# A change to a kernel

A Trainium2 kernel in raw Bass. Each change is traced through the code before it is run; then its result is given, and at the end why.

## The inputs

From the reference program:

~~~python
D_MODEL = 2048
BATCH = 1
SEQ = 512
DEPTH = 1
HG_HEADS = 8
HG_HEAD_DIM = 128
HG_WIDTH = HG_HEADS * HG_HEAD_DIM
ML_HEADS = 4
ML_QK_DIM = 128
ML_V_DIM = 256
ML_QK_WIDTH = ML_HEADS * ML_QK_DIM
ML_V_WIDTH = ML_HEADS * ML_V_DIM
ML_CONV = 4
CHUNK = 64
D_FF = 5632
FFN_CONV = 3
EPS = 1e-6
SPLIT_SIZES = (HG_WIDTH, HG_WIDTH, HG_WIDTH, HG_WIDTH, 2 * ML_QK_WIDTH, ML_V_WIDTH, ML_V_WIDTH, ML_HEADS, ML_HEADS, D_MODEL, D_MODEL)
IN_WIDTH = sum(SPLIT_SIZES)
FG_OFFSET = sum(SPLIT_SIZES[:8])
kernel_name = "hybrid_hgrn2_mlstm_convffn_block"
_drawn_inputs = setup_inputs
def setup_inputs(seed: int = 0) -> dict:
    key = jax.random.key(seed)
    ks = jax.random.split(key, 24)
    f32 = jnp.float32
    def nrm(k, shape, scale):
        return jax.random.normal(k, shape, f32) * scale
    def gains(k, shape):
        return 1.0 + nrm(k, shape, 0.05)
    b_in = nrm(ks[6], (DEPTH, IN_WIDTH), 0.02)
    b_in = b_in.at[:, FG_OFFSET:FG_OFFSET + ML_HEADS].add(jnp.linspace(3.0, 6.0, ML_HEADS, dtype=f32))
    return {
        "x": nrm(ks[0], (BATCH, SEQ, D_MODEL), 1.0),
        "norm_mix_pre": gains(ks[1], (DEPTH, D_MODEL)),
        "norm_mix_post": gains(ks[2], (DEPTH, D_MODEL)),
        "norm_ffn_pre": gains(ks[3], (DEPTH, D_MODEL)),
        "norm_ffn_post": gains(ks[4], (DEPTH, D_MODEL)),
        "w_in": nrm(ks[5], (DEPTH, D_MODEL, IN_WIDTH), D_MODEL ** -0.5),
        "b_in": b_in,
        "hg_lb_logits": nrm(ks[7], (DEPTH + 1, HG_WIDTH), 0.1),
        "hg_norm": gains(ks[8], (DEPTH, HG_WIDTH)),
        "ml_conv_w": nrm(ks[9], (DEPTH, ML_CONV, 2 * ML_QK_WIDTH), ML_CONV ** -0.5),
        "ml_conv_b": nrm(ks[10], (DEPTH, 2 * ML_QK_WIDTH), 0.02),
        "ml_norm": gains(ks[11], (DEPTH, ML_V_WIDTH)),
        "w_up_a": nrm(ks[12], (DEPTH, HG_WIDTH, D_MODEL), HG_WIDTH ** -0.5),
        "w_up_b": nrm(ks[13], (DEPTH, ML_V_WIDTH, D_MODEL), ML_V_WIDTH ** -0.5),
        "w_out": nrm(ks[14], (DEPTH, D_MODEL, D_MODEL), D_MODEL ** -0.5),
        "ffn_w_gate": nrm(ks[15], (DEPTH, D_MODEL, D_FF), D_MODEL ** -0.5),
        "ffn_w_up": nrm(ks[16], (DEPTH, D_MODEL, D_FF), D_MODEL ** -0.5),
        "ffn_conv_w": nrm(ks[17], (DEPTH, FFN_CONV, D_FF), FFN_CONV ** -0.5),
        "ffn_conv_b": nrm(ks[18], (DEPTH, D_FF), 0.02),
        "ffn_w_down": nrm(ks[19], (DEPTH, D_FF, D_MODEL), D_FF ** -0.5),
    }
def setup_inputs(seed=0):
    import zlib
    import numpy as np
    out = dict(_drawn_inputs(seed))
    spreads = {}
    factors = {'hg_lb_logits': 6.629, 'ml_conv_b': 6.63, 'ffn_conv_b': 4.901}
    for name, (base, spread) in spreads.items():
        noise = np.random.default_rng([zlib.crc32(name.encode()), seed]).standard_normal(out[name].shape)
        drawn = base * np.exp(spread * noise) if base else spread * noise
        out[name] = __import__('jax').numpy.asarray(drawn.astype(out[name].dtype))
    for name, factor in factors.items():
        out[name] = (out[name] * factor).astype(out[name].dtype)
    return out
~~~

## The kernel

This version passes the check below. Parts that the changes do not touch are left out, as marked.

~~~python
from contextlib import ExitStack
import concourse.bass as bass
from concourse import mybir
ALU = mybir.AluOpType
ACT = mybir.ActivationFunctionType
AX = mybir.AxisListType
F32 = mybir.dt.float32
F32R = mybir.dt.float32r
ds = bass.ds
P = 128
D = 2048
T = 512
KT = D // P
# ... lines 14 to 19 left out
FG = 4
EPS = 1e-6
# ... lines 22 to 60 left out
LAST = FF_STEPS - 1
PAIRS = 4
HALF = KT // 2
TH = T // 2
# ... lines 65 to 93 left out
PLACES, HI_PLACES, NCELLS = (11, 0, 5, 1, 3, 13, 10, 7, 12, 2, 14, 9), (6, 4, 8), 12
# ... lines 95 to 121 left out
STAGES = 3
# ... lines 123 to 140 left out
def build(nc, x, norm_mix_pre, norm_mix_post, norm_ffn_pre, norm_ffn_post, w_in, b_in, hg_lb_logits, hg_norm,
# ... lines 142 to 144 left out
    out_d = out.rearrange("b t d -> (b t) d")
# ... lines 146 to 154 left out
    x1_d = nc.dram_tensor("x1_rows", (P, D), F32).ap()
    products_d = nc.dram_tensor("down_products", (7, 2, P, 2, 512), F32).ap()
    with ExitStack() as ctx:
# ... lines 158 to 177 left out
            cells = over.enter_context(nc.sbuf_tensor("cells", [P, 12, HALF * P], F32))
# ... lines 179 to 216 left out
        n_x = ar(0, 2 * D).rearrange("p (s d) -> p s d", s=2)
        n_gain = ar(16, D)
        n_xn = ar(24, 2 * D).rearrange("p (s d) -> p s d", s=2)
        n_junk = ar(40, D)
# ... lines 221 to 229 left out
        CHUNK_ROWS = (slice(0, CHUNK), slice(CHUNK, P))
# ... lines 231 to 262 left out
        x1 = ar(0, TT * D).rearrange("p (n d) -> p n d", n=TT)
        g_pre2 = ar(32, D)
        x_rows = ar(40, TT * D).rearrange("p (n d) -> p n d", n=TT)
        g_post = ar(72, D)
        junk2 = ar(80, D)
        hl = hl_flat[:, :].rearrange("p (h j r t) -> p h j r t", h=2, j=KT, r=2)
        h_of = {G1: hl_flat[:, 0:4096], G2: hl_flat[:, 4096:8192], G3: hl_flat[:, 8192:12288], G7: hl_flat[:, 12288:16384],
                G5: h_t1[:, :], G6: h_t2[:, :], G4: h_t4[:, :]}
        h_of = {q: t.rearrange("p (j r t) -> p j r t", j=HALF, r=2) for q, t in h_of.items()}
        D2_ = D // 2
        LEFT, RIGHT = slice(0, D2_), slice(D2_, D)
        rows_t3 = ar(32, 2 * D2_).rearrange("p (n d) -> p n d", n=2)
        Q = HALF * P
        op_hi, op_lo = ([op_ring[:, s, part, :] for s in range(3)] + [op_3[:, part * Q:(part + 1) * Q]] for part in range(2))
        op_sum = [sum_ring[:, s, 1, :] for s in range(3)] + [ar(68, Q)]
        SUM1, SUM2 = quads[:, 5, :], quads[:, 4, :]
        places = [cells[:, s, :] for s in range(12)] + [ar(60 + 4 * s, Q) for s in range(3)]
        places_parts = [cell_parts[:, s, :] for s in range(12)] + [more_parts[:, s * Q:(s + 1) * Q] for s in range(3)]
        cell_rows, cell_lo = ([t[s] for s in PLACES] for t in (places, places_parts))
        hi_cells = [places_parts[s] for s in HI_PLACES]
        early_rows, early_lo = ({q: t[:, 12288 + Q * k:12288 + Q * (k + 1)] for k, q in enumerate((G1, G2))} for t in (h_rows, hl_flat))
        tail_raw, tail_lo, tail_hi = ([t[:, q * Q:(q + 1) * Q] for t in ts for q in range(4)] for ts in (
            (h_rows[:, 0:4096], ar(16, 4096)), (hl_flat[:, 0:4096], h_t2), (h_t1, hl_flat[:, 4096:8192])))
        act_rows = ar(48, 6 * T).rearrange("p (r n t) -> p r n t", r=6, n=2)
        act_lo = act_rows_parts[:, :].rearrange("p (r n t) -> p r n t", r=6, n=2)
        act_hi = act_parts[:, :].rearrange("p (s n t) -> p s n t", s=2, n=2)
        AR11, AR21, AR12, AR22, AR5, AR6 = range(6)
        ACT_ROW = {D5: AR21, D6: AR5, D3: AR6, D4: AR22, D2: AR12, D7: AR5, D1: AR6}
        ACT_HI = {D5: 0, D6: 1, D3: 0, D4: 1, D2: 0, D7: 1, D1: 0}
        a0 = 72 * KB
        ff_pad = arena[:, a0:a0 + 2 * (T + 2)].rearrange("p (s t) -> p s t", s=2)
        a0 += 2 * (T + 2)
        ff_x = arena[:, a0:a0 + 3 * T].rearrange("p (s t) -> p s t", s=3)
        X1, X2, X3 = range(3)
        a0 += 3 * T
        stage = arena[:, a0:a0 + STAGES * T].rearrange("p (s t) -> p s t", s=STAGES)
        a0 += STAGES * T
        assert a0 == 88 * KB + 4 and a0 + 4 * KB <= ARENA
        STAGE_FIRST, STAGE_STEP = (3, 2, 3), (10, 9, 9)
        acc = [h_rows[:, 12288 + D * n:12288 + D * (n + 1)] for n in range(2)] + [h_rows[:, 8192 + D * n:8192 + D * (n + 1)] for n in range(2)]
        JOIN_CELLS = ((1, 2, 6), (0, 10, 7))
# ... lines 304 to 310 stand in the diff
        gbias = small[:, 72:73]
        cols = small[:, 128:176].rearrange("p (n k c) -> p n k c", n=TT, k=3)
        ss = small[:, 176:192]
        ms = small[:, 192:200]
        rstd = small[:, 200:208]
        neg_half = small[:, 208:216]
        dec = small[:, 216:232].rearrange("p (h c) -> p h c", c=2)
        den = small[:, 232:240]
        ones_col = small[:, 240:242]
        decm = small[:, 250:254]
        ss2 = small[:, 260:264]
        ps = ctx.enter_context(nc.psum_tensor("ps", [P, 8, 512], F32))
        def bank2(b, h):
            return ps[:, b:b + 2, :].rearrange("p b c -> p (b c)").rearrange("p (h c) -> p h c", h=h)
        hT_, hA_, hO_ = bank2(0, HG_H), bank2(2, HG_H), bank2(4, HG_H)
        mX = [ps[:, h, 0:ML_AUG] for h in range(ML_H)]
        HALF_V = ML_D // 2
        mN = [[(ps[:, 4 + h, 0:ML_AUG], slice(0, ML_AUG))] for h in range(2)]
        mN += [[(ps[:, 6, HALF_V * h:HALF_V * (h + 1)], slice(0, HALF_V)),
                (ps[:, 4 + h, ML_AUG:ML_AUG + HALF_V + 1], slice(HALF_V, ML_AUG))] for h in range(2)]
        mDEN = ps[:, 4:6, ML_D:ML_D + HALF_V + 2:HALF_V + 1].rearrange("p b c -> p c b")
        mN_low = ps[:, 4:6, 0:ML_D]
        mN_high = [ps[:, 6, 0:ML_D].rearrange("p (h c) -> p h c", h=2), ps[:, 4:6, ML_AUG:ML_AUG + HALF_V]]
        ML_BANK = 7
        mKQ = ps[:, 0, :].rearrange("p (h c) -> p h c", h=ML_H)
        mKT = ps[:, 1, :].rearrange("p (h c) -> p h c", h=ML_H)
        mM = ps[:, 2, :].rearrange("p (h c) -> p h c", h=ML_H)
        mR = ps[:, 3, :].rearrange("p (h c) -> p h c", h=ML_H)
        mOT = bank2(4, 8)
        raw_loaded = [sem(f"raw_loaded{s}") for s in range(RING)]
        hi_ready = sem("hi_ready")
        lo_ready = sem("lo_ready")
        unit_done = sem("unit_done")
        cm_evac = sem("cm_evac")
        x_loaded = [sem(f"x_loaded{s}") for s in range(2)]
        gain_loaded = sem("gain_loaded")
# ... lines 347 to 373 left out
        read_back = [sem(f"read_back{s}") for s in range(4)]
# ... lines 375 to 404 left out
        dn_evac, tail_done, down_evac = sem("dn_evac"), sem("tail_done"), sem("down_evac")
        acc_added = [sem(f"acc_added{n}") for n in range(STAGES)]
        acc_joined = sem("acc_joined")
        z_gain_loaded = sem("z_gain_loaded")
        fin_squares, fin_ms_ready, fin_rstd_ready, fin_gain_dve, fin_done_dve, out_stored = (sem(n) for n in ("fin_squares", "fin_ms_ready", "fin_rstd_ready", "fin_gain_dve", "fin_done_dve", "out_stored"))
# ... lines 410 to 456 left out
                engine.wait_ge(op_done, done(i + step, x, q))
        def copied(i, p, q):
            if isinstance(i, int) and i == 0 and p < 2:
                return IN_SUMS + COPIES_OPENING.index((p, q)) + 1
            return IN_SUMS + 4 * (PAIRS * i + p) + (G1, G5, G6, G4).index(q) + 1
        def added(i, p, q):
            order = FOLD_OPENING if opening(i, p) else FOLD_ORDER[p]
            return IN_PARTS + 3 * (PAIRS * i + p) + order.index(q) + 1
        def folded(i, p, q):
            order = FOLD_OPENING if opening(i, p) else FOLD_ORDER[p]
            return IN_FOLDS + 4 * (PAIRS * i + p) + order.index(q) + 1
        def tile_ends(i, p):
            return G2 if p == 0 and not opening(i, p) else G3
        def bank_of(p, q):
            return {G5: 6, G3: 6, G2: 7}.get(q, 4 + p % 2)
        def source_of(x, q):
            return (x, {G1: A11, G2: A12, G4: A22, G5: S1, G6: S2, G3: S4, G7: A21,
                        D5: B12Y, D6: V2, D3: B22Y, D4: V2, D2: B21Y, D7: B22X, D1: B11X}[q])
        def sum_of(x, q):
            return (x, {G5: S1, G6: S2, G3: S4, G7: S3, D5: V1, D6: V2, D4: V4, D7: V3}[q])
        def lo_of(i, x, q):
            if q == G1 and not early(i, x, q):
                return (x, LO1)
            if q == G2 and (x == 1 and not early(i, x, q) or opening(i, x)):
                return (x, LO2)
            return (x, LO6) if q == D6 else None
        def down_index(i, b, q):
            return len(DOWNS) * i - DOWN_X + DOWNS.index((b, q))
        def act_index(i, q):
            return 7 * i - 5 + ACT_ORDER.index(q) + 1
        def act_sum_index(i, s):
            return 4 * i - 3 + ACT_SUMS.index(s) + 1
        ACT_END = 7 * LAST
        TAIL_SIGNALS = ((0, 2), (1, 2), (2, 3), (5, 1), (6, 2), (7, 1), (9, 1), (11, 2))
        def all_added(s):
            return 16 * (STAGE_FIRST[s] + STAGE_STEP[s] * (LAST - 1) + (7, 7, 6)[s])
# ... lines 493 to 499 stand in the diff
            def load(u, s, src):
                sp.wait_ge(lo_ready, u + 1)
                j, n = src.shape[1], src.shape[2]
                sp.dma_start(raw[:, s, :].rearrange("p (j n) -> p j n", j=j), src).then_inc(raw_loaded[s], 16)
                assert j * n == U
            def columns(first, units, w, c0, width=P):
                with sp.Fori(0, units // 2) as i:
                    for s in range(2):
                        load(first + 2 * i + s, s, w[:, :, ds(c0 + width * (2 * i + s), width)])
            def blocks(first, n, w, c0):
                with sp.Fori(0, n) as i:
                    for q in range(4):
                        load(first + 4 * i + q, q % 2, w[:, 4 * q:4 * q + 4, ds(c0 + 512 * i, 512)])
            def load_x(t):
                sp.wait_ge(xn_ready, t + 1)
                sp.dma_start(n_x[:, t % 2, :], x_d[t * P:(t + 1) * P, :]).then_inc(x_loaded[t % 2], 16)
            def load_i(i, q):
                load(U_I + 4 * i + q, q % 2, w_in_d[:, 4 * q:4 * q + 4, C_I + 512 * i:C_I + 512 * i + 512])
            sp.dma_start(gain_rows[0:P:32, :], norm_mix_pre.rearrange("l (r c) -> (l r) c", r=4)).then_inc(gain_loaded, 16)
            sp.dma_start(n_x[:, 0, 0:D // 2], x_d[0:P, 0:D // 2]).then_inc(x_first, 16)
            sp.dma_start(n_x[:, 0, D // 2:D], x_d[0:P, D // 2:D]).then_inc(x_loaded[0], 16)
            load_i(0, 0)
            load_x(1)
            load_i(0, 1)
            load_x(2)
            load_x(3)
            for i in range(2):
                for q in range(4):
                    if i or q > 1:
                        load_i(i, q)
            def load_in_quads(r):
                g, pair = group_of(r)
                c = GROUP_COLUMNS[g] + 2 * P * pair
                for part, n, k, sums, lo in ((A22, 1, 1, 1, P4), (A11, 0, 0, 3, P1), (A21, 1, 0, 3, None), (A12, 0, 1, 4, P2)):
                    if r:
                        sp.wait_ge(weights_summed, 4 * (r - 1) + sums)
# ... lines 536 to 539 left out
                    src = w_in_d[:, HALF * k:HALF * (k + 1), c + P * n:c + P * n + P]
                    sp.dma_start(quads[:, part, :].rearrange("p (j n) -> p j n", j=HALF), src).then_inc(quad_landed[part], 16)
# ... lines 542 to 554 left out
            sp.dma_start(f_all, proj_d[W_F, :, :, :].rearrange("m p t -> p m t")).then_inc(read_back[0], 16)
# ... lines 556 to 558 left out
            sp.dma_start(q_all, proj_d[W_Q, :, :, :].rearrange("m p t -> p m t")).then_inc(read_back[1], 16)
# ... lines 560 to 562 left out
            sp.dma_start(v_hg, v_d.rearrange("n p c -> p n c")).then_inc(read_back[2], 16)
# ... lines 564 to 575 left out
            def load_quad(i, p, part):
                w = w_gate_d if p % 2 == 0 else w_up_d
                n, k = {A22: (1, 1), A21: (1, 0), A11: (0, 0), A12: (0, 1)}[part]
                src = w[:, HALF * k:HALF * (k + 1), (FG * i + 2 * (p // 2) + n) * P:(FG * i + 2 * (p // 2) + n + 1) * P]
                sem_, count = landed(i, (p, part))
                sp.dma_start(cell_rows[cell_of(i, (p, part))].rearrange("p (j n) -> p j n", j=HALF), src).then_inc(sem_, 16)
            def load_down(i, b, part):
                group = i if part in (B11X, B12X, B22X) else i - 1
                f = FG * group + (0 if part in (B11Y, B12Y, B11X, B12X) else 2)
                c = 512 * b + (0 if part in (B11Y, B21Y, B11X) else D // 2)
                src = w_down_d[:, f:f + 2, c:c + 512]
                sem_, count = landed(i, (b, part))
                sp.dma_start(cell_rows[CELLS[b, part]].rearrange("p (j n) -> p j n", j=2), src).then_inc(sem_, 16)
            def store_x1(n):
                sp.wait_ge(x1_ready, n + 1)
                to = out_d[n * P:(n + 1) * P, :] if n < TT - 1 else x1_d
# ... lines 592 to 606 left out
            for k, q in enumerate((G1, G2)):
                sp.dma_start(early_rows[q].rearrange("p (j n) -> p j n", j=HALF), w_up_d[:, HALF * k:HALF * (k + 1), 0:P])\
                    .then_inc(read_back[3], 16)
# ... lines 610 to 694 left out
                load_down(i + 1, 0, B22Y)
            for i in range(FF_STEPS):
                step_loads(i)
            def gone(p, q):
                sp.wait_ge(op_done, done(LAST, p, q))
            def fetch_tail(group, d):
                src = w_down_d[:, FG * LAST + 2 * group:FG * LAST + 2 * group + 2, 512 * d:512 * d + 512]
                sp.dma_start(tail_raw[4 * group + d].rearrange("p (j n) -> p j n", j=2), src).then_inc(tail_landed(group, d)[0], 16)
            def product_back(n, q, to):
                sp.dma_start(to, products_d[q - D1, n, :, :, :].rearrange("p b c -> p (b c)")).then_inc(read_back[n], 16)
            gone(2, G7)
            for s in range(STAGES):
                sp.wait_ge(acc_added[s], all_added(s))
            product_back(0, D1, joined_parts[0][0])
            product_back(0, D6, joined_parts[0][1])
            product_back(0, D5, joined_parts[0][2])
            gone(2, G4)
            product_back(1, D1, joined_parts[1][0])
            gone(3, G1)
            for d in range(4):
                fetch_tail(0, d)
            gone(3, G5)
            product_back(1, D5, joined_parts[1][2])
            gone(3, G6)
            for d in range(4):
                fetch_tail(1, d)
            gone(3, G7)
            for n in range(2):
                product_back(n, D2, acc[n][:, LEFT])
                product_back(n, D3, acc[n][:, RIGHT])
            product_back(1, D6, joined_parts[1][1])
            gone(3, G3)
            for n in range(2):
                product_back(n, D4, acc[2 + n][:, LEFT])
                product_back(n, D7, acc[2 + n][:, RIGHT])
            gone(3, G4)
# ... lines 731 to 738 stand in the diff
        @block.tensor
        def _(pe):
            pe.sem_inc(unit_done, RING)
            pe.sem_inc(turned, 8)
            for credit in (hg_scores_done, hg_out_done, ml_scores_done):
                pe.sem_inc(credit, 1)
            def split_ready(u, part):
                if part == 0:
                    pe.wait_ge(hi_ready, u + 1)
                else:
                    pe.wait_ge(lo_ready, u + 1 + RING)
            def cm_unit(u, n, s, b0=6, k_hi=h_hi, k_lo=h_lo):
                pe.wait_ge(cm_evac, n + 1)
                w = [t[:, s, :].rearrange("p (j n) -> p j n", j=KT) for t in (w_hi, w_lo)]
                split_ready(u, 0)
                for k in (k_hi, k_lo):
                    for j in range(KT):
                        pe.matmul(ps[:, b0 + s, :], w[0][:, j, :], k[:, j, :], start=(k is k_hi and j == 0), stop=False)
                split_ready(u, 1)
                for j in range(KT):
                    last = pe.matmul(ps[:, b0 + s, :], w[1][:, j, :], k_hi[:, j, :], start=False, stop=(j == KT - 1))
                last.then_inc(unit_done, 1)
            def unit_opens(u, n, s, js=range(KT)):
                bank = ML_BANK if n >= M_ML else 6 + s
                pe.wait_ge(cm_evac, n + 2 if n >= M_ML else n + 1)
                w = w_hi[:, s, :].rearrange("p (j n) -> p j n", j=KT)
                split_ready(u, 0)
                for j in js:
                    pe.matmul(ps[:, bank, :], w[:, j, :], h_hi[:, j, :], start=(j == 0), stop=False)
            def unit_goes_on(u, n, s):
                bank = ML_BANK if n >= M_ML else 6 + s
                w = [t[:, s, :].rearrange("p (j n) -> p j n", j=KT) for t in (w_hi, w_lo)]
                for j in range(KT):
                    pe.matmul(ps[:, bank, :], w[0][:, j, :], h_lo[:, j, :], start=False, stop=False)
                split_ready(u, 1)
                for j in range(KT):
# ... lines 775 to 925 left out
            for i in range(TT):
# ... lines 927 to 942 left out
                if i == 0:
                    pe.wait_ge(read_back[2], 16)
# ... lines 945 to 1120 left out
            def times_h(i, x, q, pos, bank, between=None, middle=None):
                o = ops_before(i) + pos
                src, apart = source_of(x, q), lo_of(i, x, q)
                part_hi = hi_cells[hi_slot(i, pos)].rearrange("p (j n) -> p j n", j=HALF)
                part_lo = early_lo[q] if early(i, x, q) else cell_lo[cell_of(i, src if apart is None else apart)]
# ... lines 1126 to 1171 left out
            def down(i, b, q, pos):
# ... lines 1173 to 1181 left out
                for n in range(2):
                    tok = slice(n * P, n * P + P)
# ... lines 1184 to 1239 left out
            def tail(d, n, bank, group, first, last):
                part_hi, part_lo = (t[4 * group + d].rearrange("p (j n) -> p j n", j=2) for t in (tail_hi, tail_lo))
                half, tok = n // 2, slice((n % 2) * P, (n % 2) * P + P)
# ... lines 1243 to 1269 left out
            for n in HALVES[1]:
                for d in range(4):
                    pe.wait_ge(down_evac, 2 * d + n % 2 + 1)
# ... lines 1273 to 1277 left out
        def _(act):
# ... lines 1279 to 1291 left out
            def square(t):
                act.wait_ge(x_loaded[t % 2], 16 * (t // 2) + 16)
                act.wait_ge(ms_ready, t + 1)
                act.activation(n_junk, n_x[:, t % 2, :], ACT.Square, accum_out=ss[:, 0:1]).then_inc(sq_done, 1)
            act.wait_ge(x_first, 16)
            act.activation(n_junk[:, 0:D // 2], n_x[:, 0, 0:D // 2], ACT.Square, accum_out=ss[:, 1:2]).then_inc(sq_done, 1)
            act.wait_ge(x_loaded[0], 16)
            act.activation(n_junk[:, D // 2:D], n_x[:, 0, D // 2:D], ACT.Square, accum_out=ss[:, 0:1]).then_inc(sq_done, 1)
            act.wait_ge(gain_loaded, 16 + 1)
            act.copy(n_gain[:, 1536:D], ps[:, 3, :]).then_inc(gain_loaded, 1)
# ... lines 1302 to 1358 left out
            def in_copy(r, q, to, free):
# ... lines 1360 to 1362 left out
                cols = slice(TH, T) if q == P2 else slice(0, T)
                act.copy(to, ps[:, bank, cols]).then_inc(product_copied, 1)
# ... lines 1365 to 1439 left out
            act.wait_ge(read_back[0], 16)
# ... lines 1441 to 1535 left out
            def out_square(i, n):
# ... lines 1537 to 1541 left out
                act.activation(junk2[:, 0:512], ps[:, n, :], ACT.Square, accum_out=ss[:, ds(4 * n + i, 1)]).then_inc(o_sq, 1)
            def out_half_squares(k, s):
# ... lines 1544 to 1552 left out
                act.activation(junk2[:, 0:512], ps[:, bank + s, :], ACT.Square,
                               accum_out=ss[:, 4 * n + block:4 * n + block + 1]).then_inc(o_sq, 1)
# ... lines 1555 to 1586 left out
            def hi(i, pos):
# ... lines 1588 to 1594 left out
                if early(i, x, q):
                    act.wait_ge(read_back[3], 32)
# ... lines 1597 to 1600 left out
                rows = early_rows[q] if early(i, x, q) else cell_rows[cell_of(i, source)]
                act.copy(hi_cells[hi_slot(i, pos)], rows).then_inc(op_hi_ready, 1)
            def keep_product(i, p, q, bank):
# ... lines 1604 to 1611 left out
                cols = slice(TH, T) if q == G4 else slice(0, T)
                act.copy(to[:, cols], ps[:, bank, cols]).then_inc(product_copied, 1)
# ... lines 1614 to 1636 left out
            def down_copy(i, b, q):
                m = DOWNS.index((b, q))
                act.wait_ge(op_done, done(i, b, q))
                for n in range(2):
                    use, s = (2 * m + n) // STAGES, (2 * m + n) % STAGES
                    past(act, acc_added[s], 16 * (STAGE_FIRST[s] + STAGE_STEP[s] * (i - 1) + use))
                    act.copy(stage[:, s, :], ps[:, 2 * (m % 2) + n, :]).then_inc(dn_evac, 1)
# ... lines 1644 to 1740 left out
            hi(0, 11)
            keep_product(0, 0, G4, 4)
            first_tap(0, 0, 1)
            keep_product(0, 1, G5, 6)
            for k in range(len(OPENING), len(FIRST)):
                interval(0, k)
            with act.Fori(1, LAST) as i:
                down_copy(i - 1, 1, D1)
                for k in range(OPS):
                    interval(i, k)
            down_copy(LAST - 1, 1, D1)
            for k in range(len(FINAL) + 1):
                interval(LAST, k)
                if k == len(BOTH) + 1:
                    tail_rows_hi(0)
                elif k > len(FINAL) - 3 and k < len(FINAL):
                    for d in range(2):
                        tail_part_hi(0, 2 * (k + 2 - len(FINAL)) + d)
            tail_rows_hi(2)
            tail_part_hi(1, 0)
            tail_rows_hi(3)
            for d in range(1, 4):
                tail_part_hi(1, d)
            squares = [0]
            def final_square(n, d):
                count = squares[0]
                squares[0] += 1
                act.wait_ge(down_evac, count + 1)
                if count:
                    act.wait_ge(fin_squares, count)
                act.activation(z_junk, acc[n][:, 512 * d:512 * d + 512], ACT.Square,
                               accum_out=ss[:, 4 * n + d:4 * n + d + 1]).then_inc(fin_squares, 1)
            def final_scale(n):
                act.wait_ge(fin_rstd_ready, n + 1)
                act.wait_ge(fin_gain_dve, (7, 8, 12)[n])
                act.activation(acc[n], acc[n], ACT.Copy, scale=rstd[:, n:n + 1]).then_inc(fin_scaled, 1)
# ... lines 1777 to 1791 stand in the diff
            pool.memset(ident[:, :], 0.0).then_inc(consts, 1)
            pool.memset(ones_col, 1.0).then_inc(consts, 1)
            pool.memset(neg_half, -0.5).then_inc(mem_zero, 1)
            pool.wait_ge(consts, 2)
            pool.affine_select(out=ident[:, :], in_=ident[:, :], compare_op=ALU.not_equal, fill=1.0, base=0,
                               pattern=[[-1, P]], channel_multiplier=1).then_inc(consts, 1)
            def tile_rows(v):
                return v.rearrange("l (n p) -> (l n) p", p=P)
            taps = ffn_conv_w.rearrange("l k (n p) -> (l k) n p", p=P)
            rows = [(0, PB, tile_rows(b_in[:, 0:C_IG])), (0, PB_GATES, tile_rows(b_in[:, C_GA:C_GA + 2 * D])),
                    (0, PLB, tile_rows(hg_lb_logits)), (0, PHG, tile_rows(hg_norm)), (0, PML, tile_rows(ml_norm)),
                    (0, PCB, tile_rows(ml_conv_b)), (1, PCW - 128, ml_conv_w.rearrange("l k (n p) -> (l k n) p", p=P)),
                    (1, PFB - 128, tile_rows(ffn_conv_b)), (1, PFW0 - 128, taps[0, :, :]), (2, 0, taps[1, :, :]),
                    (2, FT, taps[2, :, :])]
            def power(n, a=0):
                return pool.tensor_tensor(rstd[:, a:a + n], ms[:, a:a + n], neg_half[:, 0:n], ALU.pow)
            pool.wait_ge(mem_zero, 1)
            for t in range(TT):
                pool.wait_ge(ms_ready, t + 2)
                pool.wait_ge(xn_ready, t + 2)
                power(1).then_inc(rstd_ready, 1)
                if t in (1, 2):
                    for tile, r0, src in rows[:6] if t == 1 else rows[6:]:
                        pool.dma_start(prow[r0:r0 + src.shape[0], tile, :], src).then_inc(prm_loaded, 16)
                if t == 3:
                    pool.dma_start(vbias_hg, row_on_all(b_in, C_I, HG_W)).then_inc(vbias_loaded, 16)
                    for k in range(2):
                        pool.dma_start(gbias[32 * k:32 * k + ML_H, :],
                                       b_in[0, C_IG + ML_H * k:C_IG + ML_H * (k + 1)].unsqueeze(1)).then_inc(gbias_loaded, 16)
            pool.memset(hg_mask, 1.0).then_inc(hg_mask_ready, 1)
            pool.wait_ge(hg_mask_ready, 1)
            pool.memset(hg_mask.rearrange("p (c k) -> p c k", k=CHUNK)[:, :, 0:1], 0.0).then_inc(hg_mask_ready, 1)
            for i in range(2):
                pool.wait_ge(tok_evac, 4 + 4 * i + 4)
                pool.dma_start(v_d[:, :, 512 * i:512 * i + 512].rearrange("n p c -> p n c"), v_half).then_inc(v_stored, 16)
# ... lines 1827 to 1875 left out
            pool.dma_start(g_post, row_on_all(norm_mix_post, 0, D)).then_inc(g_post_loaded, 16)
# ... lines 1877 to 1879 left out
            pool.dma_start(g_pre2, row_on_all(norm_ffn_pre, 0, D)).then_inc(x2_loaded, 16)
# ... lines 1881 to 1891 left out
            def add_product(i, b, q):
                m = DOWNS.index((b, q))
                for n in range(2):
                    s = (2 * m + n) % STAGES
                    pool.wait_ge(dn_evac, 2 * down_index(i, b, q) + n + 1)
                    dst, src = products_d[q - D1, n, :, b, :], stage[:, s, :]
                    if i == (0 if q in (D1, D7) else 1):
                        pool.dma_start(dst, src).then_inc(acc_added[s], 16)
                    else:
                        pool.dma_start(dst, src, accum_op=ALU.add).then_inc(acc_added[s], 16)
# ... lines 1902 to 1904 left out
            def final_add(n):
                pool.wait_ge(fin_scaled, n + 1)
                pool.wait_ge(tile_stored[n], tiles_stored(n) + 16)
                pool.dma_start(out_d[n * P:(n + 1) * P, :], acc[n], accum_op=ALU.add).then_inc(acc_added[n], 16)
            def final_power(n):
                pool.wait_ge(fin_ms_ready, n + 1)
                power(1, n).then_inc(fin_rstd_ready, 1)
# ... lines 1912 to 1919 left out
        def _(dve):
# ... lines 1921 to 1928 left out
            def then(ins):
                made[0] += 1
                ins.then_inc(dve_step, 1)
                dve.wait_ge(dve_step, made[0])
            dve.memset(m_prev[:, 0:1], 0.0)
            def row_ms(t, total, a):
                dve.wait_ge(sq_done, t + 2)
                dve.tensor_scalar(ms[:, a:a + 1], total, 1.0 / D, EPS, ALU.mult, ALU.add).then_inc(ms_ready, 1)
            def row_scale(t, src, gain, to, a):
                dve.wait_ge(rstd_ready, t + 1)
                dve.scalar_tensor_tensor(out=to, in0=src, scalar=rstd[:, a:a + 1], in1=gain, op0=ALU.mult,
                                         op1=ALU.mult).then_inc(xn_ready, 1)
            def turned_lo(t, banks, groups=range(4)):
                n = t % TT
                for g in groups:
                    dve.wait_ge(h_hi_ready, 4 * t + g + 1)
                    rows, tok = slice(4 * g, 4 * g + 4), slice(n * P, (n + 1) * P)
                    dve.tensor_tensor(h_lo[:, rows, tok], ps[:, banks[g], :].rearrange("p (k t) -> p k t", k=4),
                                      f32(h_hi[:, rows, tok]), ALU.subtract).then_inc(h_lo_ready, 1)
            def half_scaled(t, halves=(0, 1)):
                dve.wait_ge(rstd_ready, t + 1)
                for half, signal in [((slice(0, D // 2), xn_left), (slice(D // 2, D), xn_ready))[s] for s in halves]:
                    if t == 0 and signal is xn_ready:
                        dve.wait_ge(gain_loaded, 16 + 2)
                    dve.scalar_tensor_tensor(out=n_xn[:, t, half], in0=n_x[:, t, half], scalar=rstd[:, 0:1], in1=n_gain[:, half],
# ... lines 1954 to 1958 left out
            then(dve.tensor_scalar(ms[:, 1:2], ss[:, 1:2], 1.0 / D, EPS, ALU.mult, ALU.add))
            dve.wait_ge(sq_done, 2)
            dve.scalar_tensor_tensor(out=ms[:, 0:1], in0=ss[:, 0:1], scalar=1.0 / D, in1=ms[:, 1:2], op0=ALU.mult,
# ... lines 1962 to 1965 left out
            row_ms(1, ss[:, 0:1], 0)
# ... lines 1967 to 1973 left out
            row_ms(2, ss[:, 0:1], 0)
# ... lines 1975 to 1980 left out
            row_ms(3, ss[:, 0:1], 0)
# ... lines 1982 to 2015 left out
            def parameters(q):
                if q == 1:
                    dve.wait_ge(prm_turned, 1)
                    then(dve.tensor_copy(prm[:, 0:248], ps[:, 4, 0:248]))
                    dve.tensor_copy(prm[:, 256:344], ps[:, 4, 256:344]).then_inc(prm_ready, 1)
                    then(dve.tensor_tensor(lb_t[:, 0:8], prm[:, PLB:PLB + 8], prm[:, PLB + 8:PLB + 16], ALU.max))
                    then(dve.tensor_tensor(lb_t[:, 8:16], prm[:, PLB:PLB + 8], lb_t[:, 0:8], ALU.subtract))
                    dve.tensor_tensor(lb_t[:, 16:24], prm[:, PLB + 8:PLB + 16], lb_t[:, 0:8], ALU.subtract).then_inc(prm_ready, 1)
                elif q == 3:
                    dve.wait_ge(act_step, 1)
                    then(dve.tensor_tensor(lb_t[:, 0:8], lb_t[:, 8:16], lb_t[:, 16:24], ALU.add))
                    then(dve.reciprocal(lb_t[:, 0:8], lb_t[:, 0:8]))
                    then(dve.tensor_tensor(lb, lb_t[:, 8:16], lb_t[:, 0:8], ALU.mult))
                    then(dve.tensor_scalar(omlb, lb, -1.0, 1.0, ALU.mult, ALU.add))
# ... lines 2030 to 2036 left out
            def block_of_h(k, t, to):
                rows, tok = slice(HALF * k, HALF * k + HALF), slice(TH * t, TH * t + TH)
                then(dve.tensor_tensor(to, f32(h_hi[:, rows, tok]), f32(h_lo[:, rows, tok]), ALU.add))
# ... lines 2040 to 2171 left out
            def hg_queries(i):
# ... lines 2173 to 2175 left out
                if i == 0:
                    dve.wait_ge(read_back[1], 16)
# ... lines 2178 to 2187 left out
            def hg_state(new, old, c, update):
                for h in range(HG_H):
                    ins = dve.scalar_tensor_tensor(out=heads(new)[:, h, :], in0=heads(old)[:, h, :], scalar=dec[:, h, c:c + 1],
                                                   in1=update[:, h, :], op0=ALU.mult, op1=ALU.add)
                return ins
            def hg_step(i, last):
# ... lines 2194 to 2205 left out
                dve.tensor_reduce(ss[:, 0:8], heads(hg_sb), AX.X, ALU.add).then_inc(hg_sums, 1)
                dve.wait_ge(hg_sums, i + 1)
                dve.tensor_scalar(ms[:, 0:8], ss[:, 0:8], 1.0 / P, EPS, ALU.mult, ALU.add).then_inc(hg_ms_ready, 1)
# ... lines 2209 to 2212 left out
                dve.tensor_tensor(heads(hg_on), heads(hg_on), rstd[:, 0:8].unsqueeze(2).broadcast_to([P, HG_H, P]),
# ... lines 2214 to 2218 left out
                for c in range(2):
                    y = heads(hg_y)[:, :, CHUNK * c:CHUNK * c + CHUNK].rearrange("p (g e) t -> p g e t", e=2)
                    ins = dve.tensor_tensor(y, hT_[:, 4 * c:4 * c + 4, :].rearrange("p g (e t) -> p g e t", e=2), y, ALU.mult)
# ... lines 2222 to 2228 left out
            for s in range(2):
                then(dve.memset(qk_pre[s][:, 0:3], 0.0))
# ... lines 2231 to 2243 left out
            def rows_max(c):
                span, end = slice(c * P, (c + 1) * P), slice((c + 1) * P - 1, (c + 1) * P)
                then(dve.tensor_tensor_scan(row_m[:, span], row_a[:, span], row_a[:, span], m_prev[:, c:c + 1], ALU.max,
                                            ALU.max))
                then(dve.tensor_tensor(m_prev[:, c + 1:c + 2], row_b[:, end], row_m[:, end], ALU.add))
            def rows_step(q):
                if q == 0:
                    then(dve.memset(mask_row, 1.0))
                    then(dve.memset(ml_chunks(mask_row)[:, :, 0:1], 0.0))
                    dve.wait_ge(gates_done, 1)
                    dve.wait_ge(gbias_loaded, 32)
                    then(dve.tensor_scalar(row_a, ps[0:ML_H, 4, :], gbias[0:ML_H, :], None, ALU.add))
                    then(dve.tensor_scalar(row_t, ps[32:32 + ML_H, 4, :], gbias[32:32 + ML_H, :], None, ALU.add))
                    then(dve.tensor_tensor(row_a, ps[WG:WG + ML_H, 4, :], row_a, ALU.add))
                    then(dve.tensor_tensor(row_t, ps[WG + 32:WG + 32 + ML_H, 4, :], row_t, ALU.add))
                    dve.scalar_tensor_tensor(out=row_w, in0=row_t, scalar=-1.0, in1=row_t, op0=ALU.mult,
                                             op1=ALU.min).then_inc(rows_ready, 1)
                elif q == 1:
                    dve.wait_ge(act_step, 4)
                    then(dve.scalar_tensor_tensor(out=row_t, in0=row_t, scalar=0.0, in1=row_w, op0=ALU.min,
                                                  op1=ALU.subtract))
                    then(dve.tensor_tensor_scan(row_b, mask_row, row_t, 0.0, ALU.mult, ALU.add))
                    then(dve.tensor_tensor(row_a, row_a, row_b, ALU.subtract))
# ... lines 2267 to 2275 left out
            def cols_step(q):
                if q == 3:
                    dve.wait_ge(cols_turned, 1)
                    dve.tensor_copy(cols.rearrange("p n k c -> p (n k c)"), ps[:, 4, 0:48])
# ... lines 2280 to 2294 left out
            def ml_state(first, end):
                for h in range(first, end):
                    state = heads(ml_c, ML_H)[:, h, :]
                    ins = dve.scalar_tensor_tensor(out=state, in0=state, scalar=decm[:, h:h + 1], in1=mX[h], op0=ALU.mult,
# ... lines 2299 to 2305 left out
            def ml_step(i):
                m = M_ML + i
                dve.wait_ge(ml_scores_done, i + 2)
                col = cols[:, ds(i, 1), :, :].rearrange("p n k c -> p (n k) c")
# ... lines 2310 to 2334 left out
                for part in range(2):
                    ins = dve.tensor_tensor(hm[:, 2:4, HALF_V * part:HALF_V * (part + 1)], mN_high[part],
# ... lines 2337 to 2339 left out
                for part in range(2):
                    dve.wait_ge(ml_squares, 2 * i + part + 1)
                    dve.tensor_reduce(ss[:, 2 * part:2 * part + 2], heads(ml_sq, ML_H)[:, 2 * part:2 * part + 2, :], AX.X,
                                      ALU.add).then_inc(den_step, 1)
                dve.wait_ge(den_step, 6 * i + 6)
                dve.tensor_scalar(ms[:, 0:4], ss[:, 0:4], 1.0 / ML_V, EPS, ALU.mult, ALU.add).then_inc(ml_ms_ready, 1)
                ml_state(1, ML_H)
                dve.wait_ge(ml_rstd_ready, i + 1)
                dve.tensor_tensor(heads(ml_h, ML_H), heads(ml_h, ML_H),
                                  rstd[:, 0:4].unsqueeze(2).broadcast_to([P, ML_H, ML_V]), ALU.mult).then_inc(ml_normed, 1)
# ... lines 2350 to 2387 left out
            def out_half_evac(block, n):
                dve.wait_ge(o_sq, 1 + OUT_AT[block, n] + 1)
                part = slice(512 * block, 512 * block + 512)
# ... lines 2391 to 2397 left out
            def mix_ms(n):
                out_half_evac(3, n)
                then(dve.tensor_reduce(ms[:, n:n + 1], ss[:, 4 * n:4 * n + 4], AX.X, ALU.add))
                dve.tensor_scalar(ms[:, n:n + 1], ms[:, n:n + 1], 1.0 / D, EPS, ALU.mult, ALU.add).then_inc(mix_ms_ready, 1)
            def x1_rows(n):
                dve.wait_ge(mix_rstd_ready, n + 1)
                dve.wait_ge(o_evac, 4 + OUT_AT[3, n] + 1)
                dve.scalar_tensor_tensor(out=x1[:, n, :], in0=x1[:, n, :], scalar=rstd[:, n:n + 1], in1=x_rows[:, n, :],
# ... lines 2406 to 2410 left out
            def x1_scale_half(n, cols, signal):
                dve.wait_ge(rstd_ready, TT + n + 1)
                dve.scalar_tensor_tensor(out=x_rows[:, n, cols], in0=x1[:, n, cols], scalar=rstd[:, 4 + n:5 + n],
                                         in1=g_pre2[:, cols], op0=ALU.mult, op1=ALU.mult).then_inc(signal, 1)
# ... lines 2415 to 2417 left out
            def weight_sum(i, key):
# ... lines 2419 to 2431 left out
                a, b, to = (cell_rows[cell_of(i, (x, part))] for part in (a, b, to))
                dve.tensor_tensor(to, a, b, ALU.add if s == S1 else ALU.subtract).then_inc(weights_summed, 1)
            def lo(i, pos):
# ... lines 2435 to 2442 left out
                else:
                    to, rows = cell_lo[cell_of(i, source if apart is None else apart)], cell_rows[cell_of(i, source)]
# ... lines 2445 to 2611 left out
            def tail_rows_lo(f):
                dve.wait_ge(act_hi_ready, ACT_END + (1 if f == 0 else f))
                if f == 0:
                    to, part = (slice(AR11, AR21 + 1), slice(0, 2)), act_lo[:, AR5:AR6 + 1, :, :]
                else:
                    to, part = (slice(AR12, AR22 + 1), slice(f - 2, f - 1)), act_hi[:, :, f - 2:f - 1, :]
# ... lines 2618 to 2623 left out
            def join(to, part):
                dve.tensor_tensor(to, to, part, ALU.add).then_inc(acc_joined, 1)
            def join_first(n):
                p1, p6, p5 = joined_parts[n]
                dve.wait_ge(read_back[n], 16 + 16 * 7)
                join(p6, p1)
                join(acc[n][:, LEFT], p1)
                dve.wait_ge(acc_joined, 4 * n + 1)
                join(acc[n][:, RIGHT], p6)
                dve.wait_ge(acc_joined, 4 * n + 3)
                join(acc[n][:, RIGHT], p5)
            def join_second(n):
                p1, p6, p5 = joined_parts[n]
                join(acc[2 + n][:, RIGHT], p6)
                dve.wait_ge(acc_joined, 8 + 3 * n + 1)
                join(acc[2 + n][:, LEFT], acc[2 + n][:, RIGHT])
                join(acc[2 + n][:, RIGHT], p5)
            for k in range(len(FINAL) + 1):
                interval(LAST, k)
                if k == len(BOTH) + 3:
                    tail_rows_lo(0)
                elif k > len(FINAL) - 3 and k < len(FINAL):
                    for d in range(2):
                        tail_part_lo(0, 2 * (k + 2 - len(FINAL)) + d)
            tail_rows_lo(2)
            tail_rows_lo(3)
            for d in range(4):
                tail_part_lo(1, d)
            join_first(0)
            join_first(1)
            tiles_done = [0]
            def down_tile(n, d):
                tiles_done[0] += 1
                dve.wait_ge(tail_done, tiles_done[0])
                dve.wait_ge(acc_joined, (4, 8, 11, 14)[n])
                part = acc[n][:, 512 * d:512 * d + 512]
                dve.tensor_tensor(part, part, ps[:, TILE_BANKS[n % 2][d], :], ALU.add).then_inc(down_evac, 1)
            def gain_dve(n, d, to=None):
                dve.wait_ge(fin_squares, 2 * d + n + 1 if n < 2 else 4 * n + d + 1)
                part = acc[n][:, 512 * d:512 * d + 512]
                dve.tensor_tensor(part if to is None else to, part, z_gain[:, 512 * d:512 * d + 512], ALU.mult)\
                    .then_inc(fin_gain_dve, 1)
            def final_mean(n):
# ... lines 2667 to 2680 stand in the diff
            dve.wait_ge(z_gain_loaded, 16)
            for d in range(3):
                for n in HALVES[0]:
                    gain_dve(n, d)
            for n in HALVES[0]:
                final_mean(n)
# ... lines 2687 to 2708 stand in the diff
_OUT_SHAPE = (1, T, D)
def kernel(**inputs):
    import numpy as np
    import concourse.bacc as bacc
    from concourse.bass_utils import run_bass_kernel_spmd
    nc = bacc.Bacc("TRN2", target_bir_lowering=False, num_devices=1)
    arrays, args = {}, []
    for name in _INS:
        a = np.ascontiguousarray(inputs[name])
        arrays[f"in_{name}"] = a
        args.append(nc.dram_tensor(f"in_{name}", a.shape, mybir.dt.from_np(a.dtype), kind="ExternalInput").ap())
    args.append(nc.dram_tensor("out", _OUT_SHAPE, F32, kind="ExternalOutput").ap())
    build(nc, *args)
    r = run_bass_kernel_spmd(nc, [arrays], core_ids=[0])
    return r.results[0]["out"]
~~~

## The check

Each version is built for the chip and then run in the instruction-level simulator with its race detector on. The run must end, and the outputs must be finite and agree with the reference within bounds. A version can fail by a data race, a semaphore race, a deadlock, NaN or inf, wrong values, a read of memory that it has not written, or a refusal by the build. The simulator fills memory that was never written with NaN and refuses most reads of bytes that still belong to an earlier tile.

## Change 1, to the kernel above

~~~diff
--- before.py
+++ after.py
@@ -304,7 +304,8 @@
         joined_parts = [[cell_rows[c] for c in JOIN_CELLS[n]] for n in range(2)]
         x1_last = cells[:, 2:4, :].rearrange("p s d -> p (s d)")
         z_gain = cells[:, 8:10, :].rearrange("p s d -> p (s d)")
-        z_junk, z_last = stage[:, 0, :], stage[:, 1, :]
+        z_junk = stage[:, 0, :]
+        z_last = [cell_rows[JOIN_CELLS[0][d // 2]][:, 512 * (d % 2):512 * (d % 2) + 512] for d in range(4)]
         lb = small[:, 0:8]
         omlb = small[:, 8:16]
         lb_t = small[:, 16:40]
@@ -493,7 +494,7 @@
         def tail_landed(group, d):
             c, loads = TAIL_SIGNALS[4 * group + d]
             return cell_landed[c], 16 * (loads_before[c] + len(LANDINGS_FIRST[c]) + len(LANDINGS[c]) * (LAST - 1) + loads + 1)
-        LAST_COLS = ((0, 1024), (1024, 1536), (1536, D))
+        LAST_COLS = ((0, 1), (1, 3), (3, 4))
         TILE_BANKS = ((0, 2, 6, 4), (1, 3, 7, 5))
         @block.sync
         def _(sp):
@@ -731,8 +732,8 @@
             sp.dma_start(z_gain, row_on_all(norm_ffn_post, 0, D)).then_inc(z_gain_loaded, 16)
             sp.dma_start(x1_last, x1_d).then_inc(read_back[3], 16)
             for k, (a, b) in enumerate(LAST_COLS):
-                sp.wait_ge(fin_done_dve, k + 1)
-                sp.dma_start(out_d[3 * P:, a:b], acc[3][:, a:b]).then_inc(out_stored, 16)
+                sp.wait_ge(fin_done_dve, b)
+                sp.dma_start(out_d[3 * P:, 512 * a:512 * b], acc[3][:, 512 * a:512 * b]).then_inc(out_stored, 16)
             sp.wait_ge(out_stored, 16 * 3)
             for n in range(STAGES):
                 sp.wait_ge(acc_added[n], all_added(n) + 16)
@@ -1777,15 +1778,12 @@
             for d in range(4):
                 for n in HALVES[0]:
                     final_square(n, d)
-            final_square(2, 0)
             final_scale(0)
-            final_square(2, 1)
             final_scale(1)
-            final_square(2, 2)
-            final_square(2, 3)
-            final_square(3, 0)
+            for d in range(4):
+                final_square(2, d)
             final_scale(2)
-            for d in range(1, 4):
+            for d in range(4):
                 final_square(3, d)
         @block.gpsimd
         def _(pool):
@@ -2667,14 +2665,19 @@
                 dve.wait_ge(fin_squares, 6 + n + 1 if n < 2 else 4 * n + 4)
                 then(dve.tensor_reduce(ms[:, n:n + 1], ss[:, 4 * n:4 * n + 4], AX.X, ALU.add))
                 dve.tensor_scalar(ms[:, n:n + 1], ms[:, n:n + 1], 1.0 / D, EPS, ALU.mult, ALU.add).then_inc(fin_ms_ready, 1)
-            def last_rows(n):
-                dve.wait_ge(fin_rstd_ready, n + 1)
+            def last_gain(d):
+                dve.wait_ge(acc_joined, 14)
+                dve.wait_ge(down_evac, 12 + d + 1)
+                dve.tensor_tensor(z_last[d], acc[3][:, 512 * d:512 * d + 512], z_gain[:, 512 * d:512 * d + 512], ALU.mult)\
+                    .then_inc(fin_gain_dve, 1)
+            def last_rows():
+                dve.wait_ge(fin_rstd_ready, 3 + 1)
                 dve.wait_ge(fin_gain_dve, 16)
                 dve.wait_ge(read_back[3], 48)
-                for a, b in LAST_COLS:
-                    src = z_last if b == D else acc[n][:, a:b]
-                    dve.scalar_tensor_tensor(out=acc[n][:, a:b], in0=src, scalar=rstd[:, n:n + 1],
-                                             in1=x1_last[:, a:b], op0=ALU.mult, op1=ALU.add).then_inc(fin_done_dve, 1)
+                for d in range(4):
+                    cols = slice(512 * d, 512 * d + 512)
+                    dve.scalar_tensor_tensor(out=acc[3][:, cols], in0=z_last[d], scalar=rstd[:, 3:4],
+                                             in1=x1_last[:, cols], op0=ALU.mult, op1=ALU.add).then_inc(fin_done_dve, 1)
             for d in range(4):
                 for n in HALVES[0]:
                     down_tile(n, d)
@@ -2687,22 +2690,22 @@
                 gain_dve(n, 3)
             join_second(0)
             join_second(1)
-            down_tile(2, 0)
-            for d in range(1, 4):
+            for d in range(4):
                 down_tile(2, d)
-                gain_dve(2, d - 1)
+            for d in range(3):
+                gain_dve(2, d)
             final_mean(2)
             gain_dve(2, 3)
-            down_tile(3, 0)
-            for d in range(1, 3):
+            for d in range(4):
                 down_tile(3, d)
-                gain_dve(3, d - 1)
-            gain_dve(3, 2)
-            down_tile(3, 3)
-            dve.wait_ge(down_evac, 16)
-            gain_dve(3, 3, z_last)
-            final_mean(3)
-            last_rows(3)
+                last_gain(d)
+            dve.wait_ge(fin_squares, 15)
+            then(dve.tensor_reduce(ms[:, 3:4], ss[:, 12:15], AX.X, ALU.add))
+            then(dve.tensor_scalar(ms[:, 3:4], ms[:, 3:4], 1.0 / D, EPS, ALU.mult, ALU.add))
+            dve.wait_ge(fin_squares, 16)
+            dve.scalar_tensor_tensor(out=ms[:, 3:4], in0=ss[:, 15:16], scalar=1.0 / D, in1=ms[:, 3:4], op0=ALU.mult,
+                                     op1=ALU.add).then_inc(fin_ms_ready, 1)
+            last_rows()
 _INS = ["x", "norm_mix_pre", "norm_mix_post", "norm_ffn_pre", "norm_ffn_post", "w_in", "b_in", "hg_lb_logits", "hg_norm",
         "ml_conv_w", "ml_conv_b", "ml_norm", "w_up_a", "w_up_b", "w_out", "ffn_w_gate", "ffn_w_up", "ffn_conv_w",
         "ffn_conv_b", "ffn_w_down"]
~~~

### Trace

1. The hunks in order.
 - Names: `z_last` becomes four 512-column views of `cell_rows[JOIN_CELLS[0][d // 2]]`; `z_junk` stays `stage[:, 0, :]`.
 - `LAST_COLS` now counts blocks: (0,1), (1,3), (3,4).
 - SP: the wait is `fin_done_dve >= b`, the store covers columns 512a to 512b.
 - ACT: order of `final_square` and `final_scale` for tiles 2 and 3.
 - DVE: `last_gain(d)` writes `z_last[d]`; `last_rows()` does four blocks and four `fin_done_dve`.
 - DVE main sequence: tile 2 gains after all its `down_tile`s; tile 3 interleaved; the mean of tile 3 split into three blocks plus one.

2. Size of `z_last`. `JOIN_CELLS[0] = (0...)` is `(1, 2, 6)`, so d = 0,1 use `cell_rows[1]` and d = 2,3 use `cell_rows[2]`. `cell_rows[s] = places[PLACES[s]]`, each `HALF * P` = 8·128 = 1024 columns, so blocks 0:512 and 512:1024 fit. PLACES[1] = 0 and PLACES[2] = 5, so the bytes are `cells[:, 0, :]` and `cells[:, 5, :]`. `x1_last` is `cells[:, 2:4]`, `z_gain` is `cells[:, 8:10]`. No overlap. `JOIN_CELLS[1] = (0, 10, 7)` gives PLACES 11, 14, 7: places 11, 7 in cells and 14 in the arena. No overlap either.

3. Who still uses cells 0 and 5 when `last_gain(0)` writes? `joined_parts[0] = [cell_rows[1], cell_rows[2], cell_rows[6]]` = p1, p6, p5. Readers: `join_first(0)`: `join(p6, p1)` and `join(acc[0][LEFT], p1)`, `join(acc[0][RIGHT], p6)`; `join_second(0)`: `join(acc[2][RIGHT], p6)`. All on DVE with `acc_joined` increments. Does `join_second(0)` count within 14? `join_first` makes 4 joins each, 8 in all; `join_second` makes 3 each, 14 in all. `last_gain` waits `acc_joined >= 14`, so all readers and writers are complete. Every increment comes from DVE in order. Writers by DMA: `product_back(0, D1/D6, ...)` ended before `read_back[0]` was awaited. `join_first(0)` waits 16 + 112 = 128; eight `product_back(0, …)` cannot be read off as exceeding: D1, D6, D5, D2, D3, D4, D7 are seven, plus one earlier. Closed.

4. Does another DMA write cells 0 or 5 late? SP's tail rows go to `tail_raw` (`h_rows`, arena 16), `z_gain` and `x1_last` to cells 8,9 and 2,3. The tail of SP between `gone(3, G4)` and the `z_gain` load is left out or unchanged context; the passing code held `z_gain` there. Weight loads into cells end before `gone(3, G4)`-era ops. The weights in these cells were replaced by the products already. Closed.

5. Legality of `last_gain`: in0 `acc[3]` = `h_rows[:, 8192+2048:12288]`, in1 `z_gain`, out cells, all SBUF F32 full partitions. Which write precedes? `down_tile(3, d)` writes the block in place, `down_evac` +1. Order of `down_evac`: `HALVES[0]` tiles give 8, tile 2 gives 9–12, tile 3 gives 13–16. `last_gain(d)` waits 12 + d + 1, which is exactly `down_tile(3, d)`. `z_gain` was awaited by `z_gain_loaded`, 16. The read-after-write on one engine is covered.

6. ACT's `final_square(3, d)` reads `acc[3]` block d, and now nothing overwrites it until `last_rows`. `final_square` waits `down_evac >= count + 1`. ACT order: 8 for tiles 0 and 1 (d outer, n inner), 4 of tile 2, 4 of tile 3. Count 8 waits 9 = `down_tile(2,0)`; count 12 waits 13. Matching.
 The DVE order for tiles 0/1 is d outer, n inner, matching. `last_rows` overwrites `acc[3]`: is it after all squares? It follows `fin_rstd_ready >= 4`, which follows `fin_ms_ready` 4, itself after `fin_squares >= 16`. DVE itself waits 16. Closed.

7. `z_junk` is written by every square. The wait `fin_squares >= count` orders each on the former. The old `z_last = stage[:, 1, :]` is gone. `stage` readers were the pool's DMAs, and the squares came only after; unchanged.

8. `fin_gain_dve` counts. Gains for tiles 0,1: d = 0..2 gives 6, then for each n `final_mean(n)` followed by `gain_dve(n, 3)`; 7 and 8. Tile 2: gains 9–11, then `gain_dve(2, 3)` = 12. Tile 3: 13–16. `final_scale(n)` waits (7, 8, 12). `last_rows` waits 16. Correct.

9. Tile 2 in place: `gain_dve(2, d)` waits `fin_squares >= 4*2 + d + 1` = 9, 10, 11, so the square of block d is done before the block is overwritten. `final_mean(2)` waits 4·2 + 4 = 12. Then `gain_dve(2,3)` waits 12. The gain's read of `down_tile(2,d)`'s output is after `fin_squares`, which followed `down_evac`. Closed.

10. Deadlock walk. ACT: eight squares need `down_evac` 1–8. `final_scale(0)` waits `fin_rstd_ready >= 1` and `fin_gain_dve >= 7`; both are reached without further ACT work beyond 8 squares: `final_mean(1)` needs 6 + 1 + 1 = 8. `final_scale(1)` needs 8. Then DVE runs `join_second`, `down_tile(2, 0..3)`, which wait on `tail_done` 9–12 and `acc_joined` 11.
 `down_tile(2,·)` waits `acc_joined >= 11` and tile 3 waits 14, both after the joins. Then `gain_dve(2,0)` waits for `final_square(2,0)`, which ACT issues after `final_scale(1)`, whose needs are met. `final_scale(2)` waits `fin_rstd_ready >= 3` and gain 12; neither needs ACT's squares of tile 3. Then `down_tile(3, d)`, `last_gain(d)` need no ACT. DVE waits `fin_squares` 15, which ACT gives after `final_scale(2)`. No cycle.
 PE: for `HALVES[1]` it waits `down_evac >= 2*d + n % 2 + 1`, at most 8, so all banks of tiles 0/1 are freed. Bank reuse: tile 2 into `TILE_BANKS[0]`, d waits 2d+1 = evacuation of (0,d). Same as before.

11. Tile 3's PE work order is n outer, d inner, and DVE's `tail_done` count 13 + d follows it. Unchanged.

12. The split mean. `ss[:, 12:15]` are the accumulators of `final_square(3, 0..2)`, `4*3 + d`. `fin_squares >= 15` covers counts 12–14. The reduce sums three; scaled 1/D plus EPS, through `then`, which waits each `dve_step`. Next `ss[:, 15:16]` times `1.0 / D` plus `ms[:, 3:4]`, after 16. Output `ms[:, 3:4]` equals the full mean plus EPS. In-place on one element per partition is plain elementwise. The same form as the printed opening one (`in0=ss[:, 0:1], scalar=1.0 / D, in1=ms[:, 1:2]`). Immediate scalar is fp32, legal.
 Does ACT writing `ss[:, 15]` collide with the reduce over 12:15? Different bytes: 12:15 excludes 15. `final_square(3,3)` may run during the reduce; disjoint. Does `ms[:, 3:4]` have another reader? The pool's `power(1, 3)` waits `fin_ms_ready >= 4`; the earlier three come from tiles 0–2, in order.

13. `power(1, n)` writes `rstd[:, 3:4]`; `last_rows` waits `fin_rstd_ready >= 4`. Does the pool reach `final_power(3)` without waiting on something later? The pool's sequence at the end is left out, and unaltered. It likely interleaves `final_power` and `final_add`; `final_add(2)` waits `fin_scaled >= 3`, and `final_scale(2)` precedes the tile 3 squares in ACT without any need of tile 3. If the pool does `final_power(2)` before `final_add(0)`, `final_add` then only waits later; ACT's `final_scale(0)`, `final_scale(1)` need only rstd 1 and 2. Any pool order that ran before: could `final_power(1)` stand behind `final_add(0)`? That needs `final_scale(0)`, which needs gain 7, given once DVE passes `final_mean(0)`. No new dependency on later items arises.

14. `last_rows` in detail: reads `z_last[d]` (waited through `fin_gain_dve >= 16`), `rstd[:, 3:4]`, `x1_last[:, cols]`, writes `acc[3][:, cols]`. `read_back[3] >= 48`: 32 early plus `x1_last`'s 16. Is `acc[3]`'s former reader, `last_gain(d)`, complete? Yes, by the 16. Value: gain·acc·rstd + x1, as before.

15. SP stores: a=0,b=1 waits 1, columns 0:512; a=1,b=3 waits 3, columns 512:1536; a=3,b=4 waits 4, columns 1536:2048. Coverage of 2048 is complete, three stores, `out_stored` 48 = 16·3. Is `fin_done_dve` incremented elsewhere? The printed uses are only here. Is `LAST_COLS` used elsewhere? Only in the SP loop as printed.

16. One more reading hazard: `cells[:, 0]`/`[:, 5]` were weights in `places`; readers in PE use `cell_parts` (`places_parts`), and ACT's `hi` reads `cell_rows`. These end before the join products are landed there. `hi_cells` at places 6, 4, 8 are in `places_parts`. Does `cells` overlap `quads` or `op_ring`? `cells` is its own SBUF tensor opened in `over`, whose aliases are left out; the products lived there through `join_second`, and the neighbours `x1_last`, `z_gain` live there to the end. Closed.

17. Forecast: no fault found. The riskiest new access is `last_gain` writing `z_last` over p1 and p6; `dve.wait_ge(acc_joined, 14)` closes it, since the last read of p6 is among the 14 joins. The early square of the last mean is closed by `fin_squares` 15 and 16. The change is expected to pass.

Verdict before the run: it passes the check (chance of passing: 88 in 100).

### Result

The version passed the check.

## Why change 1 passed

A near version failed with a data race:

~~~text
RaceCondition: Single-core race (core 0)
READ(cells) without proper synchronization with prior op WRITE(cells) that updates read_back3 to 48, but this READ only waited on read_back3 >= 32. The prior op is SDMA packets on HWDGE queue of SP (qSPDynamicHW) engines 0,1,2,3,4,5,6,7,8,9,10,11,12,13,14,15 (#540 on engine 0).
Prior Instruction I-1235 :  SP DMACopy out=[dt.float32@cells_set+2048:[[12288, 128], [1, 2048]]] in=[dt.float32@x1_rows_set:[[2048, 128], [1, 2048]]] queue=qSPDynamicHW mode=Copy oob_is_err=True cce_op=AluOpType.bypass single_packet=False ant_dge_precooked=True  update:S[read_back3]+=16
[cut]
~~~

From that version to this one:

~~~diff
--- before.py
+++ after.py
@@ -2674,5 +2674,5 @@
                 dve.wait_ge(fin_rstd_ready, 3 + 1)
                 dve.wait_ge(fin_gain_dve, 16)
-                dve.wait_ge(read_back[3], 16)
+                dve.wait_ge(read_back[3], 48)
                 for d in range(4):
                     cols = slice(512 * d, 512 * d + 512)
~~~

The message names a read of `cells` that races with SP's load. The reading instruction is cut, but the one wait that differs places it at the DVE read of `x1_last` in `last_rows`. `x1_last` is `cells[:, 2:4, :]`, filled by SP's `sp.dma_start(x1_last, x1_d).then_inc(read_back[3], 16)`. The same semaphore was raised earlier by the two loads of `early_rows` (G1, G2), 16 each, hence ACT's `act.wait_ge(read_back[3], 32)`. The `x1_last` load therefore takes it from 32 to 48.

This version waits `dve.wait_ge(read_back[3], 48)`, which only that load can complete. The near version waits 16, already met by the early loads. Its message agrees: the write "updates read_back3 to 48", and the reader is credited with only `>= 32`. The wait of 16 does not itself give that 32, but neither value reaches 48. The printed start `cells_set+2048` with 2048 columns is cells 2 and 3, which is `x1_last`.

The rule, that a wait on a shared semaphore must count all earlier increments, follows from the code's counts and the message. The Trainium skill's DMA page adds that only the full increment means the data has landed.

The new storage is kept right by `dve.wait_ge(acc_joined, 14)`: 8 joins from `join_first` and 6 from `join_second` finish before `z_last` overwrites p1 and p6.

The trace in hindsight. Step 14 decided it: 32 early plus 16 makes 48. Step 3 closes the cell reuse by 14 joins.

Step 3's "seven, plus one earlier" holds, though it does not name the earlier one: `product_back(0, …)` uses D1, D6, D5, D2, D3, D4, D7, seven in all, 112, and the other 16 of 128 is the earlier `f_all` load, which also raises `read_back[0]`.

Step 13 rested on the left-out end of the pool block, and said "likely"; steps 4 and 16 leaned on left-out aliases and earlier loads. The pass settles these for the simulator run; the chip was not run.

To carry over. When a change rewrites a reader of a DMA-filled buffer that waits on the load's own semaphore, add up every earlier increment of that semaphore and check that the wait is at least the total including that load.
